# A change to a kernel

A Trainium2 kernel in Tile. Each change is traced through the code before it is run; then its result is given, and at the end why.

## The inputs

From the reference program:

~~~python
D_MODEL = 1024
BATCH = 1
SEQ = 2048
DEPTH = 1
DEC_BATCH = 8
DEC_SEQ = 16
PAST_LEN = 512
CHUNK = 64
Q_BLOCK = 128
DA_HEADS = 4
DA_HEAD_DIM = 64
DA_WIDTH = DA_HEADS * 2 * DA_HEAD_DIM
DN_HEADS = 4
DN_HEAD_DIM = 128
DN_WIDTH = DN_HEADS * DN_HEAD_DIM
CONV_WIDTH = 4
REL_BUCKETS = 32
REL_MAX_DIST = 128
IN_WIDTH = 4 * DA_WIDTH + 4 * DN_WIDTH + 2 * DN_HEADS + 2 * D_MODEL
DEEPNORM_ALPHA = (2.0 * DEPTH) ** 0.25
DEEPNORM_BETA = (8.0 * DEPTH) ** -0.25
LN_EPS = 1e-5
NORM_EPS = 1e-6
kernel_name = "diffattn_gdn_gated_merge_streaming_step"
F32 = jnp.float32
_first_inputs = setup_inputs
_narrow_inputs = setup_inputs
~~~

The reference program's inputs, by name, type and shape:

~~~text
x_prompt: float32 [1, 2048, 1024]
x_sample: float32 [8, 16, 1024]
c_prompt: float32 [1, 1024]
c_sample: float32 [8, 1024]
cache_k: float32 [1, 8, 512, 4, 128]
cache_v: float32 [1, 8, 512, 4, 128]
state_conv: float32 [1, 8, 3, 1536]
state_delta: float32 [1, 8, 4, 128, 128]
w_ada: float32 [1, 1024, 3072]
b_ada: float32 [1, 3072]
w_in: float32 [1, 1024, 6152]
lam_q1: float32 [1, 64]
lam_k1: float32 [1, 64]
lam_q2: float32 [1, 64]
lam_k2: float32 [1, 64]
subln_w: float32 [1, 128]
conv_w: float32 [1, 4, 1536]
a_log: float32 [1, 4]
dt_bias: float32 [1, 4]
dn_norm_w: float32 [1, 128]
w_pa: float32 [1, 512, 1024]
w_pb: float32 [1, 512, 1024]
w_out: float32 [1, 1024, 1024]
ln_g: float32 [1, 1024]
ln_b: float32 [1, 1024]
rel_table: float32 [32, 4]
~~~

## The kernel

This version passes the check below. Parts that the changes do not touch are left out, as marked.

~~~python
import heapq
import math
from contextlib import ExitStack
import numpy as np
import concourse.bass as bass
import concourse.tile as tile
from concourse import mybir
from concourse._compat import with_exitstack
F32 = mybir.dt.float32
F32R = mybir.dt.float32r
BF16 = mybir.dt.bfloat16
I32 = mybir.dt.int32
AF = mybir.ActivationFunctionType
ALU = mybir.AluOpType
AX = mybir.AxisListType.X
PSUM = bass.MemoryType.PSUM
DRAM = bass.MemoryType.DRAM
P = 128
D = 1024
KD = D // P
SEQ = 2048
BLK = 512
NBLK = SEQ // BLK
NB = 8
DT = 16
PAST = 512
H = 4
NTOK = SEQ + NB * DT
ALPHA = 2.0 ** 0.25
LAM_INIT = 0.2
LN_EPS = 1e-5
NORM_EPS = 1e-6
BIG = 1.0e30
REL0 = 255
C_QA, C_KA, C_VA, C_GA = 0, 512, 1024, 1536
C_QB, C_KB, C_VB, C_Z, C_AB, C_MA, C_MB = 2048, 2560, 3072, 3584, 4096, 4104, 5128
BUFS = dict(g=10, e=10, wt=2, ao=2, u=6, vT=2, z=1, gg=1, a=5, vv=4, k4=6, kq=2, xc=2, h=16, w=6)
def _bucket(rel):
    n = abs(rel)
    b = n if n < 8 else 8 + sum(n >= t for t in (12, 16, 23, 32, 46, 64, 91))
    return b + (16 if rel > 0 else 0)
# ... lines 42 to 44 left out
    same = (j // DT) == (i // DT)
# ... lines 46 to 80 left out
_COFF, _CARR = _constants()
GD = (2, 2)
AD = [(0, 3), (1, 1), (1, 3), (2, 3)]
RD = 4.2
RB = 0.0
NG = 8.0
WL = 0.7
HH = 0.7
WS = 1
WN = 0
MG = 13.0
GO = 1
LS = 2.0
AHEAD = 100000
_NKEEP = _COFF["neg"][0]
@with_exitstack
def layer_kernel(
    ctx: ExitStack, tc: tile.TileContext,
    x_prompt, x_sample, c_prompt, c_sample, cache_k, cache_v, state_conv, state_delta,
    w_ada, b_ada, w_in, lam_q1, lam_k1, lam_q2, lam_k2, subln_w, conv_w, a_log, dt_bias,
    dn_norm_w, w_pa, w_pb, w_out, ln_g, ln_b, rel_table, const_in,
    y_prompt, y_sample, nk_p, nv_p, ncv_p, ndl_p, nk_s, nv_s, ncv_s, ndl_s,
):
    nc = tc.nc
    x_rows = x_prompt.rearrange("b s d -> (b s) d")
    xs_rows = x_sample.rearrange("b s d -> (b s) d")
    y_rows = y_prompt.rearrange("b s d -> (b s) d")
    ys_rows = y_sample.rearrange("b s d -> (b s) d")
    W = w_in[0]
    dram = ctx.enter_context(tc.tile_pool(name="dram", bufs=1, space=DRAM))
    cp = ctx.enter_context(tc.tile_pool(name="cp", bufs=1))
    sm = ctx.enter_context(tc.tile_pool(name="sm", bufs=2))
    wk = ctx.enter_context(tc.tile_pool(name="wk", bufs=1))
    ps = ctx.enter_context(tc.tile_pool(name="ps", bufs=2, space=PSUM))
    V, S, G = nc.vector, nc.scalar, nc.gpsimd
    class Tensor:
        def __init__(self):
            self.us = 0.0
        def matmul(self, out, lhsT, rhs, **kw):
            n = math.prod(rhs.shape[1:])
            rows = 1 if rhs.dtype == BF16 or (rhs.dtype == F32R and n >= 256) else 4
            share = 4 if out.shape[0] <= 32 else 2 if out.shape[0] <= 64 else 1
            self.us += max(rows * n / 2400.0, 0.1) / share
            return nc.tensor.matmul(out, lhsT=lhsT, rhs=rhs, **kw)
        def transpose(self, out, in_, identity):
            self.us += 0.11
            return nc.tensor.transpose(out, in_, identity)
    T = Tensor()
    def ps_pp():
        return ps.tile([P, 512], F32, tag="pp", name="pp_t", bufs=2)
    def ps_t():
        return ps.tile([P, 512], F32, tag="t", name="t_t", bufs=3)
    def ps_v():
        return ps.tile([P, 512], F32, tag="v", name="v_t", bufs=1)
    def ps_g():
        return ps.tile([P, 512], F32, tag="g", name="g_t", bufs=2)
    def tl(tag, name, shape=(P, 512), dt=F32):
        return wk.tile(list(shape), dt, tag=tag, name=name, bufs=BUFS[tag])
    def t4(tag, name, nt=4):
        return tl(tag, name, (P, 4, P))[:, :nt]
    def k4(name):
        return tl("k4", name, (P, 2, 512), F32R)
    def small(n, tag, dt=F32, bufs=None):
        return sm.tile([P, n], dt, tag=tag, name=tag, **({"bufs": bufs} if bufs else {}))
    def bc(ap, n):
        return ap.unsqueeze(2).to_broadcast([ap.shape[0], ap.shape[1], n])
    def rsqrt(x, n, tag):
        yi = small(n, tag + "_i", I32)
        y = small(n, tag + "_y")
        t = small(n, tag + "_t")
        V.tensor_scalar(yi, x.bitcast(I32), 1, -1, ALU.logical_shift_right, ALU.bitwise_xor)
        V.tensor_scalar(y.bitcast(I32), yi, 1597463008, None, ALU.add)
        for _ in range(3):
            V.scalar_tensor_tensor(t, in0=y, scalar=-0.5, in1=y, op0=ALU.mult, op1=ALU.mult)
            V.tensor_tensor(t, in0=t, in1=x, op=ALU.mult)
            V.scalar_tensor_tensor(y, in0=t, scalar=1.5, in1=y, op0=ALU.add, op1=ALU.mult)
        return y
    cst = cp.tile([P, _NKEEP], F32, name="cst")
# ... lines 159 to 162 left out
    ones = cp.tile([P, 1], F32, name="ones")
    V.memset(ones, 1.0)
    def C(n, rows=P):
        o, w = _COFF[n]
        return cst[:rows, o:o + w]
    def Cd(n, rows=P):
        o, w = _COFF[n]
        return const_in[:rows, o:o + w]
    ident = C("ident")
    def ln_mean(x0, x1, mv, n):
        s6 = small(12, "ln_s")
        V.bn_stats(s6[:, 0:6], x0)
        V.bn_stats(s6[:, 6:12], x1)
        V.bn_aggr(mv[:, n, :], s6.rearrange("p (u s) -> p u s", s=6))
    def ln_stats(x0, x1, mv, r, n):
        ln_mean(x0, x1, mv, n)
        ve = small(1, "ln_v")
        V.tensor_scalar(ve, mv[:, n, 1:2], LN_EPS, None, ALU.add)
        V.tensor_copy(r[:, n:n + 1], rsqrt(ve, 1, "ln_r"))
    def ln_apply(x, mv, r, n):
        V.tensor_scalar(x, x, mv[:, n, 0:1], r[:, n:n + 1], ALU.subtract, ALU.mult)
    def rows_of(b, n):
        return xs_rows if n == 4 else x_rows[b * BLK + n * P:b * BLK + (n + 1) * P, :]
    stats = {}
    def new_stats(b):
        stats[b] = (small(10, "mv", bufs=2).rearrange("p (n s) -> p n s", s=2), small(5, "rs", bufs=2))
        return stats[b]
    cT = cp.tile([P, KD, 9], F32, name="cT")
    modT = cp.tile([P, 16, 9], F32, name="modT")
    cth = tl("kq", "cth", (P, D))[:9]
    S.activation(cth, call, AF.Tanh, scale=0.5)
    V.scalar_tensor_tensor(cth, in0=cth, scalar=1.0, in1=call, op0=ALU.add, op1=ALU.mult)
    pt = ps_t()
    for k in range(KD):
        T.transpose(pt[:, 16 * k:16 * k + 9], cth[:, k * P:(k + 1) * P], ident[:9, :9])
    S.activation(cT, pt[:, :128].rearrange("p (k r) -> p k r", r=16)[:, :, 0:9], AF.Copy, scale=0.5)
    def wide_c():
        cw_ = tl("wt", "cw_", (P, KD, 32))
        V.memset(cw_, 0.0)
        V.tensor_copy(cw_[:, :, 0:9], cT)
        return cw_
    def ada(cw_, n, tags):
        pa = ps_g()
        for k in range(KD):
            wa = tl(tags[k % len(tags)], "wa")
            nc.sync.dma_start(wa, w_ada[0][k * P:(k + 1) * P, n * 512:(n + 1) * 512])
            g_ = slice(32 * (k % 4), 32 * (k % 4) + 32)
            T.matmul(pa[g_, :], lhsT=cw_[:, k, :], rhs=wa, start=(k < 4), stop=(k >= 4))
        row = tl("u", "row")
        V.tensor_copy(row, pa)
        return row
    xt0 = []
    mv0, r0 = new_stats(0)
    for n in range(5):
        xt0.append([tl("e", "x0"), tl("e", "x1")])
    def first_rows():
        for n in range(5):
            for u in range(2):
                nc.sync.dma_start(xt0[n][u], rows_of(0, n)[:, u * 512:(u + 1) * 512])
    def first_norm():
        for n in range(5):
            ln_mean(xt0[n][0], xt0[n][1], mv0, n)
        ve = small(5, "ln_v5", bufs=1)
        V.tensor_scalar(ve, mv0[:, :, 1], LN_EPS, None, ALU.add)
        V.tensor_copy(r0, rsqrt(ve, 5, "ln_r5"))
    def first_apply(u):
        for n in range(5):
            ln_apply(xt0[n][u], mv0, r0, n)
    cw_ = wide_c()
    def modulation(n):
        ba = tl(("vT", "z", "gg", "ao")[n], "ba")[0:1]
        nc.sync.dma_start(ba, b_ada[0:1, n * 512:(n + 1) * 512])
        row = ada(cw_, n, "gga")
        pt = ps_v()
        for u in range(4):
            us = slice(u * P, (u + 1) * P)
            T.matmul(pt[:, 16 * u:16 * u + 9], lhsT=row[:, us], rhs=C("sel9"), start=True, stop=False)
            T.matmul(pt[:, 16 * u:16 * u + 9], lhsT=ba[:, us], rhs=ones[0:1].to_broadcast([1, 9]), start=False, stop=True)
        V.tensor_scalar(modT[:, 4 * n:4 * n + 4], pt[:, :64].rearrange("p (u r) -> p u r", r=16)[:, :, 0:9],
                        1.0 if n >= 2 else 0.0, None, ALU.add)
    negb = cp.tile([P, P], BF16, name="negb")
    cw = cp.tile([P, 4, 12], F32, name="cw")
    nexa = cp.tile([P, H], F32, name="nexa")
    dtb = cp.tile([P, H], F32, name="dtb")
    wab1 = cp.tile([P, KD, 16], F32R, name="wab1")
    wab2 = cp.tile([P, KD, 16], F32R, name="wab2")
# ... lines 249 to 261 left out
        pt = ps_g()
# ... lines 263 to 267 left out
    lam = cp.tile([P, 1], F32, name="lam")
    lamc = cp.tile([P, 2], F32, name="lamc")
    lamd = cp.tile([P, 1], F32, name="lamd")
    subw = cp.tile([P, 1], F32, name="subw")
    dnw = cp.tile([P, 1], F32, name="dnw")
    bias = cp.tile([P, H, 256], F32, name="bias")
    biasd = cp.tile([P, 144], F32, name="biasd")
    bv = []
    def setup_attn():
# ... lines 277 to 280 left out
        V.tensor_tensor(lamp, in0=lamv[:, 0::2, :], in1=lamv[:, 1::2, :], op=ALU.mult)
# ... lines 282 to 284 left out
        V.tensor_tensor(lam, in0=lams[:, 0:1], in1=lams[:, 1:2], op=ALU.subtract)
# ... lines 286 to 288 left out
        V.tensor_tensor(lamd, in0=C("cc")[:, 1:2], in1=lamc[:, 1:2], op=ALU.mult)
        V.tensor_tensor(lamd, in0=lamd, in1=C("cc")[:, 0:1], op=ALU.add)
# ... lines 291 to 298 left out
        for h in range(H):
            if h % 2 == 0:
                bv.append(tl("kq", "bv", (P, 2, 512)))
            pb = (ps_g, ps_pp)[h % 2]()
            T.matmul(pb[:, :384], lhsT=rtab[:, h:h + 1].to_broadcast([32, P]), rhs=oh, start=True, stop=True)
            V.tensor_copy(bv[h // 2][:, h % 2, :384], pb[:, :384])
    def place_bias():
        bscr = dram.tile([H, P, 384], F32, name="bscr")
        for h in range(H):
            nc.sync.dma_start(bscr[h], bv[h // 2][:, h % 2, :384])
        for h in range(H):
            src = bscr[h]
            nc.sync.dma_start(bias[:, h, :], bass.AP(tensor=src.tensor, offset=src.offset + 127, ap=[[383, P], [1, 256]]))
            for c in range(2):
                r0_ = 32 * h + 16 * c
                nc.sync.dma_start(biasd[r0_:r0_ + 16, :],
                                  bass.AP(tensor=src.tensor, offset=src.offset + 127, ap=[[383, 16], [1, 144]]))
        V.memset(bias[0:64, :, 192:256], -BIG)
    tscr = dram.tile([2, P, KD, NTOK], F32, name="tscr")
    ascr = dram.tile([2, P, H, NTOK], F32, name="ascr")
    gscr = dram.tile([9, D], F32, name="gscr")
    dec = {n: dram.tile([P, H, P], F32, name="dec_" + n) for n in ("q", "k", "g", "z", "xk", "xq", "xv", "v", "o")}
    lscr = [dram.tile([4, P, 16], F32, name=f"lscr{n}") for n in range(2)]
    dscr = [dram.tile([4, P, 16], F32, name=f"dscr{n}") for n in range(2)]
    gcs = [dram.tile([20, P], F32, name=f"gcs{b}") for b in range(NBLK)]
    kscr, vscr = {}, {}
    cnt = [0]
    halo = cp.tile([P, 12, 3], F32, name="halo")
    V.memset(halo, 0.0)
    state = cp.tile([P, H, P], F32, name="state")
    V.memset(state, 0.0)
    hts = {}
    def halves(x_, hi, lo, eng=G):
        V.tensor_copy(hi, x_)
        eng.tensor_tensor(lo, in0=x_, in1=hi, op=ALU.subtract)
    def next_rows(b, u):
        xs = [tl("au"[u], "xr") for _ in range(4)]
        for n in range(4):
            nc.sync.dma_start(xs[n], rows_of(b, n)[:, u * 512:(u + 1) * 512])
        for n in range(4):
            ln_apply(xs[n], *stats[b], n)
        return xs
    def half_h(b, u, hhi, hlo, xs):
        for k in range(4 * u, 4 * u + 4):
            pt = (ps_t, ps_pp)[k % 2]() if b == 0 else ps_pp()
            for n in range(4):
                T.transpose(pt[:, n * P:(n + 1) * P], xs[n][:, (k % 4) * P:(k % 4 + 1) * P], ident)
            h32 = tl("u", "h32")
            if k % 2 and b:
                V.tensor_scalar(h32, pt, modT[:, 8 + k, 0:1], modT[:, k, 0:1], ALU.mult, ALU.add)
            else:
                S.activation(h32, pt, AF.Identity, bias=modT[:, k, 0:1], scale=modT[:, 8 + k, 0:1])
            halves(h32, hhi[k][:, :512], hlo[k][:, :512], V if b == 0 and k % 2 else G)
            yield HH
        if b == 0:
            pt = ps_t()
            for n in range(4):
                T.transpose(pt[:, n * P:(n + 1) * P], xt0[4][u][:, n * P:(n + 1) * P], ident)
            h32 = tl("u", "h32")
            hd = h32.rearrange("p (n b t) -> p n b t", n=4, t=DT)
            m4 = lambda o: modT[:, o + 4 * u:o + 4 * u + 4, 1:9].unsqueeze(3).to_broadcast([P, 4, NB, DT])
            V.tensor_tensor(hd, in0=pt.rearrange("p (n b t) -> p n b t", n=4, t=DT), in1=m4(8), op=ALU.mult)
            V.tensor_tensor(hd, in0=hd, in1=m4(0), op=ALU.add)
            for n in range(4):
                halves(h32[:, n * P:(n + 1) * P], hhi[4 * u + n][:, 512:], hlo[4 * u + n][:, 512:])
    def new_h():
        return tuple([tl("h", "h" + w, (P, 640), F32R) for _ in range(KD)] for w in ("hi", "lo"))
    def make_h(b, x0):
        hts[b] = new_h()
        x1 = next_rows(b, 1)
        yield from half_h(b, 0, *hts[b], x0)
        yield from half_h(b, 1, *hts[b], x1)
        sig(("h", b), 2)
        yield 2
    def block_stats(b):
        mv, r = new_stats(b)
        for n in range(4):
            xs = [tl("u", "xs") for _ in range(2)]
            for u in range(2):
                nc.sync.dma_start(xs[u], rows_of(b, n)[:, u * 512:(u + 1) * 512])
            ln_stats(xs[0], xs[1], mv, r, n)
            yield
    steps = [(b, h) for b in range(NBLK) for h in range(H)]
    order = []
    m_alpha, m_beta = {}, {}
    for b in range(NBLK):
        rest = [(w, m) for m in range(KD) for w in range(2)]
        na, nbt = ((2, 2, 2, 2), (2, 2, 2, 2)) if b < NBLK - 1 else ((2, 2, 2, 2), (1, 2, 2, 3))
        for h in range(H):
            m_alpha[b, h] = [rest.pop(0) for _ in range(na[h])]
            m_beta[b, h] = [rest.pop(0) for _ in range(nbt[h])]
    bcol = lambda h: [c + h * P for c in (C_KB, C_QB, C_VB)]
    acol = lambda h: [c + h * P for c in (C_KA, C_QA, C_VA)]
    gcol = lambda h: [c + h * P for c in (C_GA, C_Z)]
    mcol = lambda ms: [(C_MA, C_MB)[w] + m * P for w, m in ms]
    order += bcol(0)
    for si, (b, h) in enumerate(steps):
        order += acol(h) + mcol(m_alpha[b, h] + m_beta[b, h][:GO]) + gcol(h) + mcol(m_beta[b, h][GO:])
        if si + 1 < len(steps):
            order += bcol(steps[si + 1][1])
    raws, pairs, kept = {}, {}, {}
    def new_pair():
        return tl("w", "whi", (P, KD, P), F32R), tl("w", "wlo", (P, KD, P), F32R)
    def split_w(raw, pair, key):
        k = 0
        for r in raw:
            whi, wlo = (w_[:, k:k + r.shape[1]] for w_ in pair)
            S.activation(whi, r, AF.Copy)
            V.tensor_tensor(wlo, in0=r, in1=whi, op=ALU.subtract)
            k += r.shape[1]
        kept[key] = [dram.tile([P, KD, P], F32R, name=f"wscr_{key}_{n}") for n in range(2)]
        for d, w_ in zip(kept[key], pair):
            nc.sync.dma_start(d.bitcast(F32), w_.bitcast(F32))
    def load_w(pair, key):
        for d, w_ in zip(kept[key], pair):
            nc.sync.dma_start(w_.bitcast(F32), d.bitcast(F32))
    def fetch(n):
        if n < len(order) and n not in raws and n not in pairs:
            if order[n] in kept:
                pairs[n] = new_pair()
                load_w(pairs[n], order[n])
            else:
                raws[n] = tl("w", "wraw", (P, KD, P))
                nc.sync.dma_start(raws[n], W[:, order[n]:order[n] + P].rearrange("(k p) c -> p k c", p=P))
    def split_n(n):
        if n < len(order):
            fetch(n)
            if n not in pairs:
                pairs[n] = new_pair()
                split_w([raws[n]], pairs[n], order[n])
            fetch(n + 1)
            fetch(n + 2)
    two = [("m", m) for m in range(KD)] + [("o", u, kk) for u in range(2) for kk in range(4)]
    def split_two(n):
        for key in two[:n]:
            raw = [tl("u", "wraw2", (P, 4, P)) for _ in range(2)]
            for w in range(2):
                if key[0] == "m":
                    src = (w_pa, w_pb)[w][0][:, key[1] * P:(key[1] + 1) * P].rearrange("(k p) c -> p k c", p=P)
                else:
                    _, u, kk = key
                    src = w_out[0][(2 * kk + w) * P:(2 * kk + w + 1) * P, u * 512:(u + 1) * 512].rearrange("p (k c) -> p k c", c=P)
                nc.sync.dma_start(raw[w], src)
            split_w(raw, new_pair(), "_".join(map(str, key)))
        del two[:n]
    cur = [0]
    later = []
    def proj(b, evac):
        n0 = cur[0]
        cur[0] += 1
        split_n(n0)
        whi, wlo = pairs.pop(n0)
        hhi, hlo = hts[b]
        for si, (t0, n) in enumerate([(0, 320), (320, 320)] if b == 0 else [(0, 512)]):
            pa = ps_pp()
            q = 0
            for w_, x_ in ((whi, hhi), (whi, hlo), (wlo, hhi)):
                for k in range(KD):
                    T.matmul(pa[:, :n], lhsT=w_[:, k, :], rhs=x_[k][:, t0:t0 + n], start=(q == 0), stop=(q == 23))
                    q += 1
                    if q % 4 == 0 and q < 24:
                        yield
                    if q == 4 and si == 0:
                        split_n(n0 + 1)
                    if q == 8:
                        while later:
                            later.pop(0)()
            if n == 512:
                evac([(pa[:, :512], "m", slice(0, 512))])
            elif t0 == 0:
                evac([(pa[:, :320], "m", slice(0, 320))])
            else:
                evac([(pa[:, :192], "m", slice(320, 512)), (pa[:, 192:320], "d", slice(0, P))])
            yield
    def to_dec(name, h, src, scale=1.0):
        dd = tl("u", "dd")[:, :P]
        S.activation(dd, src, AF.Copy, scale=scale)
        nc.sync.dma_start(dec[name][:, h, :], dd)
    gts = {}
    def make_gates(b):
        hhi, hlo = hts[b]
        nt = 5 if b == 0 else 4
        ab = [tl("u", "abm")] + ([tl("u", "abd")] if b == 0 else [])
        for t0, n in ([(0, 320), (320, 320)] if b == 0 else [(0, 512)]):
            pa = ps_pp()
            for k in range(KD):
                T.matmul(pa[:16, :n], lhsT=wab1[:, k, :], rhs=hhi[k][:, t0:t0 + n], start=(k == 0), stop=False)
            for k in range(KD):
                T.matmul(pa[:16, :n], lhsT=wab2[:, k, :], rhs=hlo[k][:, t0:t0 + n], start=False, stop=(k == KD - 1))
            m = min(n, 512 - t0)
            V.tensor_copy(ab[0][:16, t0:t0 + m], pa[:16, :m])
            if m < n:
                V.tensor_copy(ab[1][:16, :P], pa[:16, m:n])
            yield 0.7
        pg = ps_pp()
        for t in range(nt):
            T.matmul(pg[:, t * 8:t * 8 + 8], lhsT=ab[t // 4][:16, (t % 4) * P:(t % 4 + 1) * P], rhs=C("sel", 16), start=True, stop=True)
        ps3 = pg[:, :nt * 8].rearrange("p (t c) -> p t c", c=8)
        gg = lambda tag, bufs=None: small(20, tag, bufs=bufs).rearrange("p (t h) -> p t h", h=H)[:, :nt]
        xa = gg("xa", 1)
        V.tensor_tensor(xa, in0=ps3[:, :, 0:4], in1=dtb.unsqueeze(1).to_broadcast([P, nt, H]), op=ALU.add)
        beta = gg("beta", 2)
        S.activation(beta, ps3[:, :, 4:8], AF.Tanh, scale=0.5)
        V.tensor_scalar(beta, beta, 0.5, 0.5, ALU.mult, ALU.add)
        ea = gg("ea", 1)
        S.activation(ea, xa, AF.Abs)
        S.activation(ea, ea, AF.Exp, scale=-1.0)
        u = gg("ua", 1)
        V.tensor_scalar(u, ea, 1.0, None, ALU.add)
# ... lines 508 to 510 left out
        V.tensor_scalar(d, u, -1.0, None, ALU.add)
        V.tensor_tensor(d, in0=ea, in1=d, op=ALU.subtract)
        V.reciprocal(u, u)
        V.tensor_tensor(d, in0=d, in1=u, op=ALU.mult)
        V.tensor_tensor(l1, in0=l1, in1=d, op=ALU.add)
        V.tensor_scalar(xa, xa, 0.0, None, ALU.max)
        V.tensor_tensor(l1, in0=l1, in1=xa, op=ALU.add)
        g = gg("g", 2)
        V.tensor_tensor(g, in0=l1, in1=nexa.unsqueeze(1).to_broadcast([P, nt, H]), op=ALU.mult)
        yield 5
        pc = ps_pp()
        T.matmul(pc[:, 0:16], lhsT=C("U"), rhs=g[:, 0:4, :], start=True, stop=True)
        T.matmul(pc[:, 32:48], lhsT=ones.to_broadcast([P, P]), rhs=g[:, 0:4, :], start=True, stop=True)
# ... lines 524 to 553 left out
    bout, aout, gout = {}, {}, {}
    def conv_silu(taps, x_, y, th, dst):
        V.tensor_scalar(y, x_(3), taps(3), None, ALU.mult)
        for j in range(3):
            V.scalar_tensor_tensor(y, in0=x_(j), scalar=taps(j), in1=y, op0=ALU.mult, op1=ALU.add)
        S.activation(th, y, AF.Tanh)
        V.scalar_tensor_tensor(dst, in0=th, scalar=1.0, in1=y, op0=ALU.add, op1=ALU.mult)
    def b_proj(b, h):
        si = steps.index((b, h))
        kq = tl("kq", "kq", (P, 2, 512))
        for dst, ci, nm in ((kq[:, 0], 4 + h, "xk"), (kq[:, 1], h, "xq"), (None, 8 + h, "xv")):
            if dst is None:
                if si >= BUFS["vT"]:
                    yield ("prep", *steps[si - BUFS["vT"]])
                dst = vT = tl("vT", "vT")
            xc = tl("xc", "xc", (P, 3 + BLK))
            V.tensor_copy(xc[:, 0:3], halo[:, ci, :])
            def ev(parts, xc=xc, nm=nm):
                for p_, k, sl in parts:
                    if k == "m":
                        S.activation(xc[:, 3 + sl.start:3 + sl.stop], p_, AF.Copy)
                    else:
                        to_dec(nm, h, p_)
            yield from proj(b, ev)
            V.tensor_copy(halo[:, ci, :], xc[:, BLK:BLK + 3])
            conv_silu(lambda j: cw[:, j, ci:ci + 1], lambda j: xc[:, j:j + BLK], tl("u", "y"), tl("u", "th"), dst)
        bout[b, h] = dict(kq=kq, vT=vT)
        sig(("b", b, h), 5)
    def gate_proj(b, h):
        res = []
        si = steps.index((b, h))
        for tag, nm, ev_ in (("gg", "g", "attn"), ("z", "z", "gdn")):
            if si >= BUFS[tag]:
                yield (ev_, *steps[si - BUFS[tag]])
            g2 = tl(tag, nm + "2")
            def ev(parts, g2=g2, nm=nm):
                for p_, k, sl in parts:
                    n = sl.stop - sl.start
                    th = tl("u", "th")[:, :n]
                    S.activation(th, p_, AF.Tanh, scale=0.5)
                    if k == "m":
                        V.scalar_tensor_tensor(g2[:, sl], in0=th, scalar=1.0, in1=p_, op0=ALU.add, op1=ALU.mult)
                    else:
                        V.scalar_tensor_tensor(th, in0=th, scalar=1.0, in1=p_, op0=ALU.add, op1=ALU.mult)
                        nc.sync.dma_start(dec[nm][:, h, :], th)
            yield from proj(b, ev)
            res.append(g2)
        gout[b, h] = res
        sig(("gate", b, h), 2)
    def gdn_prep(src, sl, rows_, negm, alloc, res):
# ... lines 604 to 608 left out
        pt = ps_g()
# ... lines 610 to 617 left out
        V.tensor_tensor(dcy, in0=dcy, in1=negm.unsqueeze(1).to_broadcast([P, nt, P]), op=ALU.add)
# ... lines 619 to 625 left out
        V.tensor_tensor(brk, in0=rk, in1=sl("beta"), op=ALU.mult)
        brk2 = small(4, "brk2")[:, :nt]
        V.tensor_tensor(brk2, in0=brk, in1=rk, op=ALU.mult)
# ... lines 629 to 643 left out
        b16 = lambda n: wk.tile([P, 256], F32, tag=n, name=n, bufs=1)[:32]
        slot = cnt[0] % 2
# ... lines 646 to 653 left out
        V.scalar_tensor_tensor(l16, in0=l32[:, :, 16:32], scalar=C("em")[:, 1:2], in1=l16, op0=ALU.mult, op1=ALU.add)
# ... lines 655 to 657 left out
        tb = b16("tb").rearrange("p (i c) -> p i c", c=16)
# ... lines 659 to 667 left out
        V.tensor_tensor(irk, in0=ke, in1=rk, op=ALU.mult)
        kdx = small(4, "kdx")[:, :nt]
        V.tensor_tensor(kdx, in0=rk, in1=sl("kx"), op=ALU.mult)
        yield 1.0
        pt = ps_g()
# ... lines 673 to 679 left out
        pt = ps_g()
# ... lines 681 to 683 left out
        V.tensor_tensor(vs, in0=r3(pt), in1=bc(irk, P), op=ALU.mult)
        yield 1.0
        G.tensor_tensor(kt, in0=kt, in1=bc(kdx, P), op=ALU.mult)
# ... lines 687 to 753 left out
    def sumsq(src, acc):
        jk = wk.tile([P, P], F32, tag="jk", name="jk", bufs=1)
        S.activation(jk, src, AF.Square, accum_out=acc)
    def norm_gate(ob, ms, eps, scale, gate, nt, tag, store, ps_x, wait=None):
        me = small(4, tag + "me")[:, :nt]
        if isinstance(eps, float):
# ... lines 760 to 763 left out
        V.tensor_tensor(ob, in0=ob, in1=bc(r, P), op=ALU.mult)
# ... lines 765 to 767 left out
        gate = gate()
        pt = ps_x()
# ... lines 770 to 772 left out
        V.scalar_tensor_tensor(dst, in0=pt[:, :nt * P], scalar=scale, in1=gate, op0=ALU.mult, op1=ALU.mult)
        store(dst)
        yield
    def gdn_state(h, b, bo, gt, pr):
# ... lines 777 to 779 left out
        for t in range(4):
            ts_ = slice(t * P, (t + 1) * P)
            st = lambda n: wk.tile([P, P], F32, tag="st", name=n, bufs=3)
# ... lines 783 to 809 left out
    def gdn_decode():
        gt = gts[0]
        slots = [t4("g", f"d{n}") for n in range(10)]
# ... lines 813 to 815 left out
        st = lambda n: wk.tile([P, P], F32, tag="st", name=n, bufs=3)
# ... lines 817 to 821 left out
        pt = ps_g()
# ... lines 823 to 826 left out
        V.tensor_tensor(bm4, in0=C("bmask")[:, 0:4], in1=C("bmask")[:, 4:8], op=ALU.add)
# ... lines 828 to 864 left out
        def load(h):
            for u in range(2):
                nc.sync.dma_start(s0[h][u], state_delta[0, 4 * u:4 * u + 4, h].rearrange("b d e -> d b e"))
# ... lines 868 to 900 left out
        def update(h):
            V.tensor_tensor(vx, in0=vn[:, h, :].unsqueeze(1).to_broadcast([P, 4, P]), in1=bc(bm4, P), op=ALU.mult)
            yield 0.8
            for u in range(2):
                half = slice(64 * u, 64 * u + 64)
                pu = ps_g()
                T.matmul(pu, lhsT=pr["kd"][half, h, :], rhs=vx[half], start=True, stop=True)
                V.tensor_tensor(s0[h][u], in0=s0[h][u], in1=pu.rearrange("p (b e) -> p b e", e=P), op=ALU.add)
                nc.sync.dma_start(ndl_s[0, 4 * u:4 * u + 4, h].rearrange("b d e -> d b e"), s0[h][u])
            if h + 2 < H:
                load(h + 2)
# ... lines 912 to 920 left out
    def a_proj(b, h):
        kst, qh, ql = k4("kst"), k4("qh"), k4("ql")
        def ev(main, other, scale=1.0):
            def f(parts):
                for p_, k, sl in parts:
                    if k == "m":
                        S.activation(main[:, sl], p_, AF.Copy, scale=scale)
                    else:
                        other(p_)
            return f
        def stack(src):
            hi, lo = tl("a", "hi", dt=F32R), tl("a", "lo", dt=F32R)
            halves(src, hi, lo)
            return hi, lo
        def dma_rows(dst, r, c, src):
            nc.sync.dma_start(dst[64 * r:64 * r + 64, c, :].bitcast(F32), src[64 * c:64 * c + 64, :].bitcast(F32))
        def rows(src, dst, out):
            pt = ps_pp()
            for t in range(4):
                T.transpose(pt[:, t * P:(t + 1) * P], src[:, t * P:(t + 1) * P], ident)
            S.activation(dst, pt.rearrange("p (t d) -> p t d", d=P), AF.Copy)
            nc.sync.dma_start(out[0, 0, b * BLK:(b + 1) * BLK, h, :].rearrange("(t p) c -> p t c", p=P), dst)
        def drow(src, outs, also=None):
            pt = ps_pp()
            T.transpose(pt[:, :P], src, ident)
            r = tl("u", "ddr")[:, :P]
            S.activation(r, pt[:, :P], AF.Copy)
            nc.sync.dma_start(outs[0, :, :, h, :].rearrange("b t c -> (b t) c"), r)
            if also is not None:
                nc.sync.dma_start(also, r)
        dtile = {}
        def keep(nm):
            def f(p_):
                d = tl("u", "dd" + nm)[:, :P]
                S.activation(d, p_, AF.Copy)
                if nm == "k":
                    nc.sync.dma_start(dec["k"][:, h, :], d)
                dtile[nm] = d
            return f
# ... lines 960 to 968 left out
        if b < NBLK - 1:
            kscr[h, b] = dram.tile([P, 2, BLK], F32R, name=f"kscr{h}_{b}")
# ... lines 971 to 981 left out
        def v_rows():
            rows(v32, vr, nv_p)
            if b == 0:
                drow(dtile["v"], nv_s, dec["v"][:, h, :])
            if b < NBLK - 1:
                vscr[h, b] = dram.tile([P, 4, P], F32, name=f"vscr{h}_{b}")
                nc.sync.dma_start(vscr[h, b], vr)
            aout[b, h] = dict(kst=kst, qh=qh, ql=ql, vr=vr)
            sig(("a", b, h), 2)
        later.append(v_rows)
    def attn_parts(i):
        nk, n0 = (i + 1) * P, max(0, (i - 1) * P)
        res = []
        for c0 in range(0, nk, 512):
            e = min(nk, c0 + 512)
            f = min(e, max(c0, n0))
            if f > c0:
                res.append((c0 // 512, c0, f - c0, None))
            if e > f:
                res.append((c0 // 512, f, e - f, f - n0 + (P if i == 0 else 0)))
        return res
# ... lines 1003 to 1070 left out
            def weigh(kb):
                e1, e2 = ee[kb, 0], ee[kb, 1]
                for n, (pb, c0, pw, _) in enumerate(parts):
                    if pb == kb:
                        sl = slice(c0 - 512 * kb, c0 - 512 * kb + pw)
                        V.tensor_scalar(e1[:, sl], e1[:, sl], coef(0, n), None, ALU.mult)
                        V.scalar_tensor_tensor(e1[:, sl], in0=e2[:, sl], scalar=coef(1, n), in1=e1[:, sl], op0=ALU.mult, op1=ALU.add)
            def transposed(kb):
                e1 = ee[kb, 0]
                w = min(512, st["nk"] - kb * 512)
                pt = ps_t()
                for u in range(w // P):
                    T.transpose(pt[:, u * P:(u + 1) * P], e1[:, u * P:(u + 1) * P], ident)
                wt = tl("wt", "wt")
                (S.copy if kb % 2 == 0 else V.tensor_copy)(wt[:, :w], pt[:, :w])
                return wt, w, clock[0] + T.us + WL * LS
# ... lines 1087 to 1126 left out
    def some(gen, n):
        for _ in range(n):
            try:
                yield next(gen)
            except StopIteration:
                return
# ... lines 1133 to 1214 left out
    def attn_decode_out():
        oa = t4("ao", "oad")
        nc.sync.dma_start(oa, dec["o"])
        gd = t4("wt", "gd")
        nc.sync.dma_start(gd, dec["g"])
        yield 4
        ms = small(4, "ams")
        for h in range(H):
            sumsq(oa[:, h, :], ms[:, h:h + 1])
        yield 2.0
        yield from norm_gate(oa, ms, LN_EPS, subw, lambda: gd.rearrange("p h t -> p (h t)"), 4, "a",
                             lambda d: nc.sync.dma_start(ascr[0][:, :, SEQ:NTOK], d.rearrange("p (h t) -> p h t", h=H)), ps_t)
    def m_proj(b, ms):
        for w, m in ms:
            def ev(parts, w=w, m=m):
                for p_, k, sl in parts:
                    n = sl.stop - sl.start
                    th = tl("u", "tm")[:, :n]
                    S.activation(th, p_, AF.Tanh, scale=0.5)
                    t0 = b * BLK + sl.start if k == "m" else SEQ
                    nc.sync.dma_start(tscr[w, :, m, t0:t0 + n], th)
            yield from proj(b, ev)
    clock = [0.0]
    done = {}
    def sig(key, lat=0.0):
        done[key] = clock[0] + T.us + lat
    def plan(*streams):
        live = [[g, 0.0, None] for g in streams]
        while live:
            def when(s):
                return s[1] if s[2] is None else max(s[1], done.get(s[2], math.inf))
# ... lines 1246 to 1252 left out
            try:
                v = next(s[0])
                s[1] = clock[0] + T.us
                if isinstance(v, tuple):
                    s[2] = v
                elif v:
                    s[1] += v * LS
            except StopIteration:
                live.remove(s)
    def gate_rows():
        pt = ps_pp()
        T.transpose(pt[:36, :P], halo.rearrange("p n r -> p (n r)"), ident)
        hl = tl("u", "hl")[:36, :P]
        V.tensor_copy(hl, pt[:36, :P])
        for n in range(12):
            nc.sync.dma_start(ncv_p[0, 0][:, n * P:(n + 1) * P], hl[3 * n:3 * n + 3, :])
        cw_ = wide_c()
        for u in range(2):
            ba = tl("u", "ba")[:9]
            nc.sync.dma_start(ba, b_ada[0:1, (4 + u) * 512:(5 + u) * 512].to_broadcast([9, 512]))
            row = ada(cw_, 4 + u, "u")
            pt = ps_pp()
            T.matmul(pt[:9], lhsT=C("sel9"), rhs=row, start=True, stop=True)
            V.tensor_tensor(ba, in0=pt[:9], in1=ba, op=ALU.add)
            V.tensor_scalar(ba, ba, 0.5, None, ALU.mult)
            nc.sync.dma_start(gscr[:, u * 512:(u + 1) * 512], ba)
            yield
    def phase_two():
        def wide(tag, tag2, src):
            res = [tl(tag, "wide"), tl(tag2, "wide")]
            for u in range(2):
                nc.scalar.dma_start(res[u], src[:, u * 512:(u + 1) * 512].to_broadcast([P, 512]))
            return res
        lng = wide("xc", "xc", ln_g[0:1, :])
        lnb = wide("z", "gg", ln_b[0:1, :])
        gate_p = tl("kq", "gate", (P, 2, 512))
        nc.scalar.dma_start(gate_p.rearrange("p u c -> p (u c)"), gscr[0:1, :].to_broadcast([P, D]))
        gate_d = tl("kq", "gate", (P, 2, 512))
        for s in range(NB):
            nc.scalar.dma_start(gate_d[DT * s:DT * s + DT].rearrange("p u c -> p (u c)"), gscr[1 + s:2 + s, :].to_broadcast([DT, D]))
        blocks = [(0, 512), (512, 512), (1024, 512), (1536, 384), (1920, 256)]
        for c0, n in blocks:
# ... lines 1295 to 1297 left out
            for w in range(2):
                for h in range(H):
# ... lines 1300 to 1303 left out
                    lo = tl("h", "alo", (P, 640), F32R)[:, :n]
                    G.tensor_tensor(lo, in0=raw, in1=hi, op=ALU.subtract)
                    ax.append((hi, lo))
            mx = []
# ... lines 1308 to 1338 left out
            def normed(t):
                z = zs[t]
                mv, r = small(2, "fmv").unsqueeze(1), small(1, "frs")
                ln_stats(z[0], z[1], mv, r, 0)
                r0_ = c0 + t * P
                dst = ys_rows if r0_ == SEQ else y_rows[r0_:r0_ + P, :]
                for u in range(2):
                    V.scalar_tensor_tensor(z[u], in0=z[u], scalar=mv[:, 0, 0:1], in1=lng[u], op0=ALU.subtract, op1=ALU.mult)
                for u in range(2):
                    V.scalar_tensor_tensor(z[u], in0=z[u], scalar=r, in1=lnb[u], op0=ALU.mult, op1=ALU.add)
                    nc.scalar.dma_start(dst[:, u * 512:(u + 1) * 512], z[u])
            def w_last(k):
                hi, lo = (tl("h", n, (P, 640), F32R)[:, :512] for n in ("wlh", "wll"))
                for d, w_ in zip(kept[f"o_1_{k // 2}"], (hi, lo)):
                    nc.sync.dma_start(w_.bitcast(F32), d[:, k % 2 * 4:k % 2 * 4 + 4].rearrange("p k c -> p (k c)").bitcast(F32))
                return hi, lo
            ws = []
            for u in range(2):
                def w_rows(kk):
                    hi, lo = k4("woh"), k4("wol")
                    for d, w_ in zip(kept[f"o_{u}_{kk}"], (hi, lo)):
                        nc.sync.dma_start(w_.rearrange("p k c -> p (k c)").bitcast(F32), d.rearrange("p k c -> p (k c)").bitcast(F32))
                    return hi, lo
                ys = [(ps_t, ps_t, ps_t, ps_v)[t]() for t in range(nt)]
                def product(t, k, hi, lo):
                    ts_ = slice(t * P, (t + 1) * P)
                    xh, xl = mx[k]
                    T.matmul(ys[t], lhsT=xh[:, ts_], rhs=hi, start=(k == 0), stop=False)
                    T.matmul(ys[t], lhsT=xh[:, ts_], rhs=lo, start=False, stop=False)
                    T.matmul(ys[t], lhsT=xl[:, ts_], rhs=hi, start=False, stop=(k == KD - 1))
                def residual(t):
                    gate = gate_d if c0 + t * P == SEQ else gate_p
                    tmp = tl("wt", "tmp")
                    V.tensor_tensor(tmp, in0=ys[t], in1=gate[:, u, :], op=ALU.mult)
                    V.scalar_tensor_tensor(zs[t][u], in0=zs[t][u], scalar=ALPHA, in1=tmp, op0=ALU.mult, op1=ALU.add)
# ... lines 1374 to 1394 left out
    def bulk():
        hts[0] = new_h()
        modulation(0)
        first_rows()
# ... lines 1399 to 1403 left out
        modulation(1)
        for _ in half_h(0, 0, *hts[0], [x[0] for x in xt0[:4]]):
            pass
        first_apply(1)
        modulation(3)
        fetch(0)
        for _ in half_h(0, 1, *hts[0], [x[1] for x in xt0[:4]]):
            pass
        sig(("h", 0), 2)
# ... lines 1413 to 1416 left out
        for si, (b, h) in enumerate(steps):
            if si:
                yield ("attn scores", *steps[si - 1])
            yield from a_proj(b, h)
            yield from m_proj(b, m_alpha[b, h])
            if b:
                split_two(2 if b == 1 else 1)
            if h == 2 and b + 1 < NBLK:
                yield from block_stats(b + 1)
            if GO:
                yield from m_proj(b, m_beta[b, h][:GO])
            yield from gate_proj(b, h)
            if h == H - 1 and b + 1 < NBLK:
                x0 = next_rows(b + 1, 0)
            yield from m_proj(b, m_beta[b, h][GO:])
            if si + 1 < len(steps):
                nb_, nh_ = steps[si + 1]
                if nb_ != b:
                    yield from make_h(nb_, x0)
                if si:
                    yield ("state", *steps[si - 1])
                yield from b_proj(nb_, nh_)
        yield from gate_rows()
        for n in ("attn scores", "state"):
            yield (n, *steps[-1])
        yield from phase_two()
    def gates():
        for b in range(NBLK):
            yield ("h", b)
            yield from make_gates(b)
    def gdn():
        g4 = lambda name: t4("g", name)
        for b, h in steps:
            yield ("b", b, h)
            yield ("gates", b)
            bo = bout.pop((b, h))
            pr = {}
            kq, vT, gt = bo["kq"], bo["vT"], gts[b]
            def src(n, t):
                ts_ = slice(t * P, (t + 1) * P)
                return kq[:, 0:2, ts_] if n is None else vT[:, ts_] if n == 2 else kq[:, n, ts_]
            rows_ = gcs[b][0:16].rearrange("(t h) i -> h t i", h=H)[h:h + 1].to_broadcast([P, 4, P])
            yield from gdn_prep(src, lambda n: gt[n][:, 0:4, h], rows_, negb, g4, pr)
            sig(("prep", b, h))
# ... lines 1461 to 1465 left out
    def attention():
        for b, h in steps:
            yield ("a", b, h)
            yield from attn(b, h)
            if (b, h) in AD:
                yield from attn_decode(AD.index((b, h)))
                if (b, h) == AD[-1]:
                    yield from attn_decode_out()
    plan(gates(), gdn(), attention(), bulk())
ENGINES = {mybir.EngineType.PE: "PE", mybir.EngineType.Activation: "ACT", mybir.EngineType.DVE: "DVE",
           mybir.EngineType.Pool: "POOL", mybir.EngineType.SP: "SP"}
HOP = dict(PE=350.0, ACT=200.0, DVE=200.0, POOL=240.0, SP=65.0)
LEAD = dict(ACT=95.0, DVE=79.0, POOL=61.0)
ISSUE = 380.0
DMA_FIRST, DMA_LAST = 700.0, 2500.0
WINDOW = 3413.0
class Work:
    def __init__(self, name, i, eng):
        self.name, self.eng, self.dma = name, eng, i.opcode == "DMACopy"
        self.outs, self.ins = ([self.access(a) for a in side if getattr(a, "bass_ap", None) is not None] for side in (i.outs, i.ins))
        self.transfer, self.port, self.cells = 0.0, False, None
        self.busy, self.last = self.cost(i)
    @staticmethod
    def access(a):
        ap, t = a.bass_ap.ap, a.bass_ap.tensor
        run = 1
        for step, n in reversed(list(ap)):
            if n != 1 and step != run:
                break
            run *= n
        return t.name, a.dtype, ap[0][1], math.prod(s[1] for s in ap[1:]), getattr(t, "space", None) != PSUM, 4 * run
# ... lines 1497 to 1530 left out
def arrange(nc, tc, names, ahead):
# ... lines 1532 to 1535 left out
        if eng is not None and i.opcode not in ("UnconditionalBranch", "Call") and i.outs:
            work.append(Work(n, i, eng))
    at = {w.name: k for k, w in enumerate(work)}
    N = len(work)
    pre, post = [0] * N, [[] for _ in work]
    def edge(a, b, sync):
        pre[b] += 1
        post[a].append((b, sync))
# ... lines 1544 to 1547 left out
    tiles = {t.name: t for t in tc.tiles}
# ... lines 1549 to 1587 left out
    after = [[] for _ in work]
    for tag, ms in by_tag.items():
        ms = sorted(ms)
        for (_, m), (k, _) in zip(ms, ms[room[tag]:]):
# ... lines 1592 to 1608 left out
    taken, live, held = dict.fromkeys(room, 0), dict.fromkeys(room, 0), {}
    order = {e: [] for e in HOP}
# ... lines 1611 to 1614 left out
    def wake(tag):
        for k in held.pop(tag, ()):
            heapq.heappush(now_[work[k].eng], rank[k])
# ... lines 1618 to 1702 left out
_INS = ['x_prompt', 'x_sample', 'c_prompt', 'c_sample', 'cache_k', 'cache_v', 'state_conv', 'state_delta',
        'w_ada', 'b_ada', 'w_in', 'lam_q1', 'lam_k1', 'lam_q2', 'lam_k2', 'subln_w', 'conv_w', 'a_log', 'dt_bias',
        'dn_norm_w', 'w_pa', 'w_pb', 'w_out', 'ln_g', 'ln_b', 'rel_table']
_OUTS = [(1, SEQ, D), (NB, DT, D), (1, 1, SEQ, H, P), (1, 1, SEQ, H, P), (1, 1, 3, 1536), (1, 1, H, P, P),
         (1, NB, DT, H, P), (1, NB, DT, H, P), (1, NB, 3, 1536), (1, NB, H, P, P)]
def kernel(**inputs):
    import concourse.bacc as _bacc
    from concourse.bass_utils import run_bass_kernel_spmd as _run
    def program(order=None):
        nc = _bacc.Bacc("TRN2", target_bir_lowering=False, num_devices=1)
        arrays, args = {}, []
        for name, a in [(n, np.ascontiguousarray(inputs[n])) for n in _INS] + [("const", _CARR)]:
            arrays[f"in_{name}_dram"] = a
            args.append(nc.dram_tensor(f"in_{name}_dram", a.shape, mybir.dt.from_np(a.dtype), kind="ExternalInput").ap())
        for i, shape in enumerate(_OUTS):
            args.append(nc.dram_tensor(f"out_{i}_dram", shape, F32, kind="ExternalOutput").ap())
        before = set(nc.inst_names())
        with tile.TileContext(nc, schedule_with_timeline_sim=True) as tc:
            layer_kernel(tc, *args)
            names = [n for n in nc.inst_names() if n not in before]
            if order is not None:
                for ns in order.values():
                    for a, b in zip(ns, ns[1:]):
                        tc.add_manual_dep(nc.get_inst_by_name(b), a,
                                          mybir.DependencyInfo(mybir.DependencyClass.NoSync, mybir.DependencyReason.SCHED_ONLY))
        return nc, tc, names, arrays
    nc, tc, names, _ = program()
# ... lines 1730 to 1733 left out
~~~

## The check

Each version is built for the chip and then run in the instruction-level simulator with its race detector on. The run must end, and the outputs must be finite and agree with the reference within bounds. A version can fail by a data race, a semaphore race, a deadlock, NaN or inf, wrong values, a read of memory that it has not written, or a refusal by the build. The simulator fills memory that was never written with NaN and refuses most reads of bytes that still belong to an earlier tile. Tile gives a tile its slot at its first write; tiles of one tag take their slots in the order in which the code first writes them, while other ready work may be reordered; a deadlock over slots is found when the kernel is built.

## Change 1, to the kernel above

~~~diff
--- before.py
+++ after.py
@@ -89,7 +89,7 @@
 WS = 1
 WN = 0
 MG = 13.0
-GO = 1
+GO = 3
 LS = 2.0
 AHEAD = 100000
 _NKEEP = _COFF["neg"][0]
@@ -196,8 +196,8 @@
     for k in range(KD):
         T.transpose(pt[:, 16 * k:16 * k + 9], cth[:, k * P:(k + 1) * P], ident[:9, :9])
     S.activation(cT, pt[:, :128].rearrange("p (k r) -> p k r", r=16)[:, :, 0:9], AF.Copy, scale=0.5)
-    def wide_c():
-        cw_ = tl("wt", "cw_", (P, KD, 32))
+    def wide_c(tag="wt"):
+        cw_ = tl(tag, "cw_", (P, KD, 32))
         V.memset(cw_, 0.0)
         V.tensor_copy(cw_[:, :, 0:9], cT)
         return cw_
@@ -331,24 +331,30 @@
     def halves(x_, hi, lo, eng=G):
         V.tensor_copy(hi, x_)
         eng.tensor_tensor(lo, in0=x_, in1=hi, op=ALU.subtract)
-    def next_rows(b, u):
-        xs = [tl("au"[u], "xr") for _ in range(4)]
-        for n in range(4):
-            nc.sync.dma_start(xs[n], rows_of(b, n)[:, u * 512:(u + 1) * 512])
-        for n in range(4):
-            ln_apply(xs[n], *stats[b], n)
+    def next_h(b):
+        mv, r = stats[b]
+        xs = []
+        for k in range(KD):
+            x_ = tl("aaaaaxxu"[k].replace("x", "xc"), "xk")
+            nc.sync.dma_start(x_.rearrange("p (n c) -> p n c", c=P),
+                              x_rows[b * BLK:(b + 1) * BLK, k * P:(k + 1) * P].rearrange("(n p) c -> p n c", p=P))
+            xs.append(x_)
+        for k, x_ in enumerate(xs):
+            pt = ps_pp()
+            for n in range(4):
+                ln_apply(x_[:, n * P:(n + 1) * P], mv, r, n)
+                T.transpose(pt[:, n * P:(n + 1) * P], x_[:, n * P:(n + 1) * P], ident)
+            S.activation(x_, pt, AF.Identity, bias=modT[:, k, 0:1], scale=modT[:, 8 + k, 0:1])
+            yield HH
         return xs
     def half_h(b, u, hhi, hlo, xs):
         for k in range(4 * u, 4 * u + 4):
-            pt = (ps_t, ps_pp)[k % 2]() if b == 0 else ps_pp()
+            pt = (ps_t, ps_pp)[k % 2]()
             for n in range(4):
                 T.transpose(pt[:, n * P:(n + 1) * P], xs[n][:, (k % 4) * P:(k % 4 + 1) * P], ident)
             h32 = tl("u", "h32")
-            if k % 2 and b:
-                V.tensor_scalar(h32, pt, modT[:, 8 + k, 0:1], modT[:, k, 0:1], ALU.mult, ALU.add)
-            else:
-                S.activation(h32, pt, AF.Identity, bias=modT[:, k, 0:1], scale=modT[:, 8 + k, 0:1])
-            halves(h32, hhi[k][:, :512], hlo[k][:, :512], V if b == 0 and k % 2 else G)
+            S.activation(h32, pt, AF.Identity, bias=modT[:, k, 0:1], scale=modT[:, 8 + k, 0:1])
+            halves(h32, hhi[k][:, :512], hlo[k][:, :512], V if k % 2 else G)
             yield HH
         if b == 0:
             pt = ps_t()
@@ -363,11 +369,11 @@
                 halves(h32[:, n * P:(n + 1) * P], hhi[4 * u + n][:, 512:], hlo[4 * u + n][:, 512:])
     def new_h():
         return tuple([tl("h", "h" + w, (P, 640), F32R) for _ in range(KD)] for w in ("hi", "lo"))
-    def make_h(b, x0):
-        hts[b] = new_h()
-        x1 = next_rows(b, 1)
-        yield from half_h(b, 0, *hts[b], x0)
-        yield from half_h(b, 1, *hts[b], x1)
+    def make_h(b, xs):
+        hts[b] = hhi, hlo = new_h()
+        for k in range(KD):
+            S.activation(hhi[k][:, :512], xs[k], AF.Copy)
+            V.tensor_tensor(hlo[k][:, :512], in0=xs[k], in1=hhi[k][:, :512], op=ALU.subtract)
         sig(("h", b), 2)
         yield 2
     def block_stats(b):
@@ -452,17 +458,19 @@
         for si, (t0, n) in enumerate([(0, 320), (320, 320)] if b == 0 else [(0, 512)]):
             pa = ps_pp()
             q = 0
-            for w_, x_ in ((whi, hhi), (whi, hlo), (wlo, hhi)):
-                for k in range(KD):
-                    T.matmul(pa[:, :n], lhsT=w_[:, k, :], rhs=x_[k][:, t0:t0 + n], start=(q == 0), stop=(q == 23))
-                    q += 1
-                    if q % 4 == 0 and q < 24:
-                        yield
-                    if q == 4 and si == 0:
-                        split_n(n0 + 1)
-                    if q == 8:
-                        while later:
-                            later.pop(0)()
+            products = [(w_, x_, k) for w_, x_ in ((whi, hhi), (whi, hlo), (wlo, hhi)) for k in range(KD)]
+            if n0 % 48 in (0, 47):
+                products = [products[8 * p + k] for k in range(KD) for p in range(3)]
+            for w_, x_, k in products:
+                T.matmul(pa[:, :n], lhsT=w_[:, k, :], rhs=x_[k][:, t0:t0 + n], start=(q == 0), stop=(q == 23))
+                q += 1
+                if q % 4 == 0 and q < 24:
+                    yield
+                if q == 4 and si == 0:
+                    split_n(n0 + 1)
+                if q == 8:
+                    while later:
+                        later.pop(0)()
             if n == 512:
                 evac([(pa[:, :512], "m", slice(0, 512))])
             elif t0 == 0:
@@ -483,7 +491,6 @@
             pa = ps_pp()
             for k in range(KD):
                 T.matmul(pa[:16, :n], lhsT=wab1[:, k, :], rhs=hhi[k][:, t0:t0 + n], start=(k == 0), stop=False)
-            for k in range(KD):
                 T.matmul(pa[:16, :n], lhsT=wab2[:, k, :], rhs=hlo[k][:, t0:t0 + n], start=False, stop=(k == KD - 1))
             m = min(n, 512 - t0)
             V.tensor_copy(ab[0][:16, t0:t0 + m], pa[:16, :m])
@@ -1259,18 +1266,30 @@
                     s[1] += v * LS
             except StopIteration:
                 live.remove(s)
-    def gate_rows():
+    def halo_rows():
         pt = ps_pp()
         T.transpose(pt[:36, :P], halo.rearrange("p n r -> p (n r)"), ident)
         hl = tl("u", "hl")[:36, :P]
         V.tensor_copy(hl, pt[:36, :P])
         for n in range(12):
             nc.sync.dma_start(ncv_p[0, 0][:, n * P:(n + 1) * P], hl[3 * n:3 * n + 3, :])
-        cw_ = wide_c()
+        yield
+    def gate_rows():
+        cw_ = wide_c("u")
         for u in range(2):
+            cs = slice((4 + u) * 512, (5 + u) * 512)
+            pa = ps_pp()
+            for k in range(0, KD, 2):
+                wa = tl("w", "wa2", (P, 2, 512))
+                nc.sync.dma_start(wa, w_ada[0][k * P:(k + 2) * P, cs].rearrange("(k p) c -> p k c", p=P))
+                for i in range(2):
+                    g_ = slice(32 * ((k + i) % 4), 32 * ((k + i) % 4) + 32)
+                    T.matmul(pa[g_, :], lhsT=cw_[:, k + i, :], rhs=wa[:, i], start=(k < 4), stop=(k >= 4))
+            row = tl("u", "row")
+            V.tensor_copy(row, pa)
+            yield
             ba = tl("u", "ba")[:9]
-            nc.sync.dma_start(ba, b_ada[0:1, (4 + u) * 512:(5 + u) * 512].to_broadcast([9, 512]))
-            row = ada(cw_, 4 + u, "u")
+            nc.sync.dma_start(ba, b_ada[0:1, cs].to_broadcast([9, 512]))
             pt = ps_pp()
             T.matmul(pt[:9], lhsT=C("sel9"), rhs=row, start=True, stop=True)
             V.tensor_tensor(ba, in0=pt[:9], in1=ba, op=ALU.add)
@@ -1425,18 +1444,20 @@
                 yield from block_stats(b + 1)
             if GO:
                 yield from m_proj(b, m_beta[b, h][:GO])
+            if (b, h) == (NBLK - 1, 1):
+                yield from gate_rows()
             yield from gate_proj(b, h)
             if h == H - 1 and b + 1 < NBLK:
-                x0 = next_rows(b + 1, 0)
+                xs = yield from next_h(b + 1)
             yield from m_proj(b, m_beta[b, h][GO:])
             if si + 1 < len(steps):
                 nb_, nh_ = steps[si + 1]
                 if nb_ != b:
-                    yield from make_h(nb_, x0)
+                    yield from make_h(nb_, xs)
                 if si:
                     yield ("state", *steps[si - 1])
                 yield from b_proj(nb_, nh_)
-        yield from gate_rows()
+        yield from halo_rows()
         for n in ("attn scores", "state"):
             yield (n, *steps[-1])
         yield from phase_two()
~~~

### Trace

1. The diff, in order.
 - `GO = 3` moves which `m_beta` columns come before `gcol` in `order` and in `bulk`.
 - `wide_c(tag="wt")` lets the caller choose the tag of `cw_`, [P, 8, 32] F32.
 - `next_rows` becomes the generator `next_h`: eight [P, 512] tiles in tags a (5), xc (2), u (1); one `pp` bank per k.
 - `half_h` drops its b > 0 forms. `make_h` now splits the eight tiles into `h`.
 - `proj` builds a list `products`, k-major when `n0 % 48` is 0 or 47.
 - `make_gates` merges two k loops into one.
 - `gate_rows` loses its halo part to `halo_rows`, and its `ada` call becomes an inline loop with `wa2` in tag `w` and `pa` in tag `pp`.
 - `bulk` calls `gate_rows` at (3, 1) before `gate_proj`, and uses `next_h` and `halo_rows`.

2. `GO = 3`. The lists `m_beta[b, h]` have length 2, and in block 3 lengths 1, 2, 2, 3. So `[:3]` takes all and `[3:]` is empty. `order` and `bulk` use the same slices, so column n and projection n agree. Each block has 4·(3+3+2) + 16 = 48 entries. The indices match.

3. `products`. For p in 0..2 and k in 0..7, `products[8 * p + k]` covers 24 distinct entries. `start=(q == 0)` and `stop=(q == 23)` count positions, so the first matmul clears the bank and the rest accumulate. n0 = 48 is the first projection of block 1, n0 = 47 the last of block 0. Only the summation order changes; the values stand.

4. `make_gates`. The first matmul has k = 0 on `wab1` with start, the last is k = 7 on `wab2` with stop. One group, one bank: closed.

5. `next_h`. `x_` column n·128+c holds token n·128+p, feature k·128+c. `ln_apply` takes column n of `mv` and `r`, which `block_stats(b + 1)` wrote at h == 2. The transpose to `pt[:, n * P:(n + 1) * P]` gives features on partitions, and `modT[:, k, 0:1]` with `modT[:, 8 + k, 0:1]` are that k's shift and scale. The ACT write into `x_` follows the four transposes that fill `pt`. `return xs` reaches `xs = yield from`. The first-block call still goes to `half_h`. Data is correct.

6. Do the held tiles of step 5 run out of slots? Tag a has 5 slots and five are held until `make_h`; `stack` in `a_proj` is emitted before and after, not in between. Tag xc has 2 and `b_proj` asks after `make_h`. One u is held, against four `xr` earlier. `make_h` waits only for readers of the old `h` tiles, all emitted before it. Whether attention's left-out lines use tag a is not printed; no conclusion rests on it.

7. `make_h`: `S.activation(hhi[k][:, :512], xs[k], AF.Copy)` rounds to F32R, and the subtraction is on VectorE, the same operand pattern as `split_w`. Legal, and the `h` tiles are first written hi0, lo0, hi1, and so on.

8. `gate_rows`, PSUM arithmetic. For k = 0 and 2, `k + i` runs over 0..3, quadrants 0..3 with start; for k = 4 and 6 the same quadrants again without start. The Trainium skill's PSUM page says groups in different quadrants of one bank are independent. So the sums are right. `wa` is [P, 2, 512] F32, 4 KiB per partition, as large as a [P, 8, 128] weight tile, so no slot grows.

9. `gate_rows`, tag `w`. `BUFS` gives w=6. How many are live when `wa2` is asked for? In block 3 every column is in `kept`, because block 0 went through all 48. So `fetch(n)` does `pairs[n] = new_pair()`, two `w` tiles, and `load_w` writes them.
 - Projection n0 calls `split_n(n0)`, which fetches n0+1 and n0+2.
 - At `q == 4` it calls `split_n(n0 + 1)`, which fetches n0+2 (present) and n0+3.
 - `pairs.pop(n0)` leaves n0+1, n0+2 and n0+3 once projection n0 ends.
 With block 3 starting at index 144, b_proj takes 144..146, step 0 takes 147..154, b_proj 155..157, `a_proj` 158..160, two alpha 161..162, two beta 163..164. So n0 = 164 when `gate_rows` starts, and the pairs of 165, 166 and 167 are loaded but not yet read. That is 6 tiles of 6.

10. Who frees a slot for the first `wa2`? Only the end of projection 165, the first in `gate_proj`, which the code emits after `gate_rows`. The pair of `split_two` in this step was written and stored before, so it is gone; it gives no spare slot beyond the six.

11. Can projection 165 run ahead of `gate_rows`? Its inputs are loaded, but its output is `pa = ps_pp()`, tag `pp`. Tiles of a tag are first written in code order. `gate_rows` has earlier `pp` tiles: `pa = ps_pp()` for u = 0, `pt`, and both again for u = 1. The first write of the first one is
 `T.matmul(pa[g_, :], lhsT=cw_[:, k + i, :], rhs=wa[:, i], ...)`
 and it reads `wa`, hence waits for the DMA into `wa2`, hence for a `w` slot.

12. The chain closes: `wa2` waits for the release of pair 165; that release waits for the matmuls of projection 165; those need a `pp` tile whose first write comes after that of `gate_rows`' `pa`; that one waits for `wa2`. The second `pp` slot does not help, since the order of first writes is what binds.

13. Test against the existing use of tag `w` beyond the six: `split_two` also calls `new_pair()` with three pairs loaded. Its writers are ACT and VectorE from `u` tiles, then a DMA out; no `pp` tile is involved, so the next projection runs ahead, frees its pair and lets the split go on. That case has no cycle. The earlier `gate_rows` loaded `wa` into tag `u`, whose tiles are transient, so it had none either. The new pairing of `w` with `pp` is what makes it.

14. Could another stream release `w`? `pairs` is popped only in `proj`, called by `bulk` alone in the printed code, and `bulk` is sequential; `wa2` itself is freed only by matmuls inside the ring. Nothing opens it.

15. `halo_rows` at the end reads `halo` after the last `b_proj`; `gscr` is written by `gate_rows` before `phase_two`. Both closed.

16. Weighing: the values, flags and operands of the other hunks hold. The slot cycle at (3, 1) rests on counts of 6 against 6 and on first-write order, so it is met on every schedule, and it is found when the kernel is built. The forecast is a deadlock over `w` and `pp`.

Verdict before the run: it deadlocks (chance of passing: 7 in 100).

### Result

The version deadlocked.

~~~text
DeadlockException: Deadlock detected!
Tile xc_20498 (needed by I-20499, InstTensorCopy from kernel.py::577) is waiting for a slot of tag 'xc' (without tag= or offset=, a tile's tag is its name) of pool 'wk' (bufs=2); all of that tag's slots are held by xc_20324, xc_20420.
Tile wa2_19771 (needed by I-19772, InstDMACopy from kernel.py::1284) is waiting for a slot of tag 'w' of pool 'wk' (bufs=6); all of that tag's slots are held by whi_19490, whi_19613, whi_19696, wlo_19491, wlo_19614, wlo_19697.
Tile tb_22751 (needed by I-22752, InstDMACopy from kernel.py::666) is waiting for a slot of tag 'tb' (without tag= or offset=, a tile's tag is its name) of pool 'wk' (bufs=1); all of that tag's slots are held by tb_21532.
If the tiles on a line above must be live at the same time, raise bufs= for their tag or give some of them another tag.
  line 1750, in kernel: nc, tc, names, _ = program()
  line 1741, in program: with tile.TileContext(nc, schedule_with_timeline_sim=True) as tc:
~~~

## Trying a fix

Steps 9 to 12 found it: wa2_19771 is refused in tag w, whose six slots hold whi/wlo 19490 to 19697, the three prefetched pairs. A repair can load w_ada outside w; tag u, used before, is not held for later projections. The xc and tb lines name later tiles, likely followers.

~~~diff
--- before.py
+++ after.py
@@ -1280,10 +1280,9 @@
             cs = slice((4 + u) * 512, (5 + u) * 512)
             pa = ps_pp()
-            for k in range(0, KD, 2):
-                wa = tl("w", "wa2", (P, 2, 512))
-                nc.sync.dma_start(wa, w_ada[0][k * P:(k + 2) * P, cs].rearrange("(k p) c -> p k c", p=P))
-                for i in range(2):
-                    g_ = slice(32 * ((k + i) % 4), 32 * ((k + i) % 4) + 32)
-                    T.matmul(pa[g_, :], lhsT=cw_[:, k + i, :], rhs=wa[:, i], start=(k < 4), stop=(k >= 4))
+            for k in range(KD):
+                wa = tl("u", "wa2")
+                nc.sync.dma_start(wa, w_ada[0][k * P:(k + 1) * P, cs])
+                g_ = slice(32 * (k % 4), 32 * (k % 4) + 32)
+                T.matmul(pa[g_, :], lhsT=cw_[:, k, :], rhs=wa, start=(k < 4), stop=(k >= 4))
             row = tl("u", "row")
             V.tensor_copy(row, pa)
~~~

Each wa2 is one 2 KiB u tile, freed by its own matmul, so pa in pp no longer waits for a weight pair. The quadrants and flags match ada. In u, gate_rows holds cw_, then row, plus one wa2 or ba: three of six slots. Left-out lines of attention or gdn may hold u tiles across the yield, but the old next_rows held four there. Later faults in phase_two could still be hidden; that is the smaller risk. Chance of passing: 85 in 100.

The patched version passed the check.

The run confirms that with `wa2` in tag `u` the build orders the whole program and the outputs agree; the patched version was not run on a chip. The patch cures the fault: the move to (3, 1) and `pa` in `pp` stay. It gives up the paired loads, so each `u` takes eight DMAs of one k where the change had four of two. The other hunks were not tested alone. No other printed place needs mending.

## Why change 1 failed

The rule is the stated one: tiles of a tag are first written in code order, so new work deadlocks if the slot it needs is freed only by work that must first write a tile of another tag, and that tile comes after one of the new work's whose first write itself waits for the slot. Before the change `gate_rows` followed the last projection, with nothing prefetched, and kept `wa` in `u`. The `pp` link is read from the code.

On a chip. The build stops while the instructions are being ordered, so no program exists and nothing reaches a chip.

The trace in hindsight. The forecast was right, and by the cause the message reports. Steps 9 to 12 decided it, and their counts hold. The result settles the `w` half, since the holders are exactly three pairs; the `pp` half stays an inference, as the message names no `pp` tile. The pass fits it: the patched version leaves `pa` in `pp` and takes only the loads out of `w`. Step 6 left tag `a` in the unprinted attention code open; the patched version keeps `next_h` as it was and passed, so its held tiles do not block the build.

To carry over. When new loads take slots from a tag that a look-ahead fills, count what the look-ahead already holds at that point, and check whether the work that frees those slots must first write a tile of another tag that comes after a tile of the new work whose own first write waits for those slots.
